# A change to a kernel

A Trainium2 kernel in raw Bass. Each change is traced through the code before it is run; then its result is given, and at the end why.

## The inputs

From the reference program:

~~~python
D_MODEL = 1024
BATCH = 1
SEQ = 256
DEPTH = 2
HEAD_DIM = 64
MOBA_HEADS = 8
SB_HEADS = 8
MOBA_WIDTH = MOBA_HEADS * HEAD_DIM
SB_WIDTH = SB_HEADS * HEAD_DIM
ATTN_IN = 3 * (MOBA_WIDTH + SB_WIDTH)
ATTN_OUT = MOBA_WIDTH + SB_WIDTH
MOBA_BLOCK = 256
MOBA_TOPK = 3
MOBA_Q_CHUNK = 32
SB_Q_BLOCK = 128
ROPE_THETA = 500000.0
ROPE_DIMS = HEAD_DIM // 4
GDN_HEADS = 8
GDN_HEAD_DIM = 128
GDN_WIDTH = GDN_HEADS * GDN_HEAD_DIM
GDN_IN = 4 * GDN_WIDTH + 2 * GDN_HEADS
GDN_CONV = 4
GDN_CHUNK = 64
FFN_HIDDEN = -(-8 * D_MODEL // (3 * 256)) * 256
N_EVEN = (DEPTH + 1) // 2
N_ODD = DEPTH // 2
EPS = 1e-6
CTX_LEN = 256
GRID_W = 64
D_FF = 2816
N_MOD = 9
D_MIX = 1024
F_GROUPS = 4
F_GROUP_DIM = 64
F_W = F_GROUPS * F_GROUP_DIM
CONV_HEADS = 4
CONV_HEAD_DIM = 64
CONV_W = CONV_HEADS * CONV_HEAD_DIM
CONV_K = 3
MLA_HEADS = 8
QK_NOPE = 64
QK_ROPE = 32
V_DIM = 64
Q_LORA = 384
KV_LORA = 256
MLA_OUT = MLA_HEADS * V_DIM
ROPE_BASE = 10000.0
AXIS_ROPE = QK_ROPE // 2
Q_BLOCK = 128
def setup_inputs(seed=0):
    out = dict(first_inputs(seed))
    for name, value in second_inputs(seed + 1).items():
        if name != "x":
            out[name + "_2"] = value
    return out
def setup_inputs(seed=0):
    import zlib
    import numpy as np
    out = dict(_drawn_inputs(seed))
    spreads = {}
    factors = {'norm_mix_g': 2.749,
     'gdn_norm_g': 4.95,
     'ctx_2': 3.817,
     'ffn1_norm_2': 8.0,
     'mix_norm_2': 5.676,
     'q_norm_2': 38.927,
     'kv_norm_2': 41.057,
     'ffn2_norm_2': 42.153,
     'final_norm_2': 8.129}
    for name, (base, spread) in spreads.items():
        noise = np.random.default_rng([zlib.crc32(name.encode()), seed]).standard_normal(out[name].shape)
        drawn = base * np.exp(spread * noise) if base else spread * noise
        out[name] = jnp.asarray(drawn.astype(out[name].dtype))
    for name, factor in factors.items():
        out[name] = (out[name] * factor).astype(out[name].dtype)
    return out
~~~

## The kernel

This version passes the check below. Parts that the changes do not touch are left out, as marked.

~~~python
from contextlib import ExitStack
import numpy as np
import concourse.bass as bass
from concourse import mybir
F32 = mybir.dt.float32
F32R = mybir.dt.float32r
I32 = mybir.dt.int32
ACT = mybir.ActivationFunctionType
ALU = mybir.AluOpType
AX_X = mybir.AxisListType.X
P = 128
D = 1024
# ... lines 13 to 265 left out
def build(nc, dram, out, stages):
# ... lines 267 to 270 left out
    with ExitStack() as stack:
# ... lines 272 to 419 left out
        def event(name):
            if name not in done:
                done[name] = sem(name)
            return done[name]
# ... lines 424 to 1107 left out
                                           in1=(ssq if q else rstd)[:, cols(c)], op0=ALU.mult, op1=ALU.mult).then_inc(event("latent_scaled"), 1)
        def latent_lo(dve, layer, k):
            _, dst, c = latent_parts(2 - layer)[k]
            n = 10 * layer + k
            dve.wait_ge(event("latent_hi"), n + 1)
            nc.vector.tensor_tensor(lat_lo[:, dst, cols(c)], tmp[:, n % 4], lat_hi[:, dst, cols(c)].bitcast(F32), ALU.subtract).then_inc(event("lat_written"), 1)
        def convolved_rows(dve, layer, f):
            V = nc.vector
            tokens = (2 - layer) * T
            tap = lambda n: vec[:, vec_at["conv_w_2"] + 6 * layer + 2 * n + f:vec_at["conv_w_2"] + 6 * layer + 2 * n + f + 1]
            u, y = proj2[:, 4 + f, 0:tokens], cv[:, f, 0:tokens]
            link(dve, V.tensor_tensor(u, u, proj2[:, 6 + f, 0:tokens], ALU.mult), "dve")
            link(dve, V.tensor_scalar(y, u, tap(1), None, ALU.mult), "dve")
            for n, to, of in ((0, 1, 0), (2, 0, 1)):
                for c in streams(tokens):
                    a = y[:, c * T + to:c * T + to + T - 1]
                    last = V.scalar_tensor_tensor(out=a, in0=u[:, c * T + of:c * T + of + T - 1], scalar=tap(n), in1=a, op0=ALU.mult, op1=ALU.add)
                link(dve, last, "dve")
        def conv_gated(layer, f):
            y = cv[:, f, 0:(2 - layer) * T]
            nc.vector.tensor_tensor(y, y, proj2[:, 2 + f, 0:(2 - layer) * T], ALU.mult).then_inc(event("conv_mixed"), 1)
        def mixer_step_vector(dve, lin, t):
            V = nc.vector
            layer = lin.weight[1]
            at_, n_s, g0 = MIXER_STEPS[layer], 2 - layer, lin.g0 - lin.more["first"]
            n = n_s * T
            if t == 2:
                dve.wait_ge(event("latents_squared"), 5 * layer + 2)
                V.tensor_tensor(ssq[:, 0:n], sq[:, 0, 0:n], sq[:, 1, 0:n], ALU.add).then_inc(event("latents_added"), 1)
            if t == 3:
                dve.wait_ge(event("latents_squared"), 5 * layer + 3)
                dve.wait_ge(event("latents_added"), 3 * layer + 1)
                V.tensor_tensor(ssq[:, 0:n], ssq[:, 0:n], sq[:, 0, 0:n], ALU.add).then_inc(event("latents_added"), 1)
            if t == at_["kv"] + 2:
                dve.wait_ge(event("latents_squared"), 5 * layer + 5)
                V.tensor_tensor(rstd[:], sq[:, 0, :], sq[:, 1, :], ALU.add).then_inc(event("latents_added"), 1)
            for k in range(*at_["parts"].get(t - 1, (0, 0))):
                latent_lo(dve, layer, k)
            if t == min(at_["parts"]):
                dve.wait_ge(s_h, lin.h_need)
            for k in range(*at_["parts"].get(t, (0, 0))):
                latent_scaled(dve, layer, k)
            if t == at_["rope"]:
                dve.wait_ge(event("k_rotated"), layer + 1)
                link(dve, V.tensor_tensor(tmp2[:], ps[:, 7, 0:T], const("sin2"), ALU.mult), "dve")
                link(dve, V.tensor_tensor(proj2[:, 13, 0:T], proj2[:, 13, 0:T], const("cos2"), ALU.mult), "dve")
                V.tensor_tensor(proj2[:, 13, 0:T], proj2[:, 13, 0:T], tmp2[:], ALU.add).then_inc(event("k_roped"), 1)
            if t == 10:
                dve.wait_ge(s_evac, g0 + t)
                convolved_rows(dve, layer, 0)
            if t == 11:
                dve.wait_ge(s_evac, g0 + t)
                conv_gated(layer, 0)
            if t == 13:
                dve.wait_ge(s_evac, g0 + t)
                convolved_rows(dve, layer, 1)
        def mixer_vector(dve, st):
            V = nc.vector
            layer, n_s = st[1], 2 - st[1]
            hi, lo = mixed_rows(st)
            dve.wait_ge(s_evac, tiles_before(st))
            conv_gated(layer, 1)
            dve.wait_ge(event("conv_mixed"), 2 * layer + 2)
            def conv_lo(f):
                dve.wait_ge(event("conv_hi"), 2 * layer + f + 1)
                return V.tensor_tensor(lo[:, 2 + f, 0:n_s * T], cv[:, f, 0:n_s * T], hi[:, 2 + f, 0:n_s * T].bitcast(F32), ALU.subtract)
            conv_lo(0)
            for i in range(2 * n_s):
                dve.wait_ge(event("mixed_hi"), 4 * layer + i + 1)
                last = V.tensor_tensor(lo[:, i % 2, cols(i // 2)], ps[:, 4 + i, 0:T], hi[:, i % 2, cols(i // 2)].bitcast(F32), ALU.subtract)
            last.then_inc(event("mixed_lo"), 1)
            conv_lo(1).then_inc(s_h, 4 * n_s)
        def mla_units(st):
            units = [(h, 0, 0, 2 * T) for h in range(HEADS)]
            return units + ([(h, T, T, T) for h in range(HEADS)] if st[1] == 0 else [])
        def mla_base(st):
            return 0 if st[1] == 0 else 16
        def rotate_query(pe, lin, h):
            L = lin.weight[1]
            pe.wait_ge(s_evac, lin.g0 + h + 1)
# ... lines 1188 to 1194 stand in the diff
            pe.wait_ge(s_evac, lin.g0 + h + 1)
            if h >= 2:
                pe.wait_ge(event("v_tok2_written"), 8 * L + h - 1)
            for t in range(4):
                last = nc.tensor.transpose(ps[:, 4 + h % 2, t * P:(t + 1) * P], kv[:, h, t * P:(t + 1) * P], ident)
            last.then_inc(event("v2_turned"), 1)
        def values_taken(act, L, h):
            act.wait_ge(event("v2_turned"), 8 * L + h + 1)
            v = ps[:, 4 + h % 2, :].rearrange("p (t n) -> p t n", t=4)[:, :, DH:P]
            nc.scalar.copy(v_tok2[:, :, h * DH:(h + 1) * DH], v).then_inc(event("v_tok2_written"), 1)
            nc.scalar.copy(kv[DH:MLA_QK, h, :], proj2[DH:MLA_QK, 13, :]).then_inc(event("keys_whole"), 1)
# ... lines 1206 to 1211 stand in the diff
            for h in range(HEADS):
                q = qh[r, h, 0:T]
                pool.wait_ge(event("q_rotated"), 8 * L + h + 1)
                nc.gpsimd.tensor_tensor(q, q, const("cos2")[r], ALU.mult).then_inc(event("q_cos_part"), 1)
        def query_roped(dve, L, h):
            r = slice(DH, MLA_QK)
            q = qh[r, h, 0:T]
            dve.wait_ge(event("q_sin_part"), 8 * L + h + 1)
            dve.wait_ge(event("q_cos_part"), 8 * L + h + 1)
            nc.vector.tensor_tensor(q, q, rot2[r, h % 2], ALU.add).then_inc(event("q_roped"), 1)
        def score_bank(st, i, t):
            return (tiles_before(st) + 2 * (i % 2) + t) % RING
        def mla_scores(pe, st, i):
            units, b0, L = mla_units(st), mla_base(st), mixer_base(st)
            h, q0, k0, nk = units[i]
            if i < 2:
                pe.wait_ge(event("q_roped"), 8 * L + 8)
                pe.wait_ge(s_evac, tiles_before(st) - 2 + 2 * i)
            else:
                pe.wait_ge(event("mla_exps"), b0 + i - 1)
            if i < HEADS:
                pe.wait_ge(event("keys_whole"), 8 * L + h + 1)
            for t in range(NT):
                last = nc.tensor.matmul(ps[:, score_bank(st, i, t), 0:nk], qh[0:MLA_QK, h, q0 + t * P:q0 + (t + 1) * P], kv[0:MLA_QK, h, k0:k0 + nk],
                                        start=True, stop=True)
            last.then_inc(event("mla_scores"), 1)
        def mixed_halves(lin):
            i = stages.index(lin)
            return i > 0 and not isinstance(stages[i - 1], Linear) and stages[i - 1][0] == "mla"
        def mla_tensor(pe, st, tile):
            mm, tr = nc.tensor.matmul, nc.tensor.transpose
            units, b0, L = mla_units(st), mla_base(st), mixer_base(st)
            i = stages.index(st)
            kv_lin, out_lin = stages[i - 1], stages[i + 1]
            turn_values(pe, kv_lin, 6)
            mla_scores(pe, st, 1)
            turn_values(pe, kv_lin, 7)
            def middle(i):
                _, _, _, nk = units[i]
                pe.wait_ge(event("mla_probs"), b0 + i + 1)
                if i == 0:
                    pe.wait_ge(event("v_tok2_written"), 8 * L + 8)
                if i >= 1:
                    pe.wait_ge(event("mla_copied_act"), b0 + i)
                    pe.wait_ge(event("mla_copied_dve"), b0 + i)
                for t in range(NT):
                    for k in range(nk // P):
                        last = tr(ps[:, 4 + t, k * P:(k + 1) * P], p2[:, i % 2, t, k * P:(k + 1) * P], ident)
                last.then_inc(event("mla_turned"), 1)
            def pair_values(b):
                pe.wait_ge(event("mla_copied_act"), b0 + 2 * b + 2)
                pe.wait_ge(event("mla_copied_dve"), b0 + 2 * b + 2)
                if b >= 2:
                    pe.wait_ge(s_h, st[2] + b - 1)
                _, _, k0, nk = units[2 * b]
                for k in range(nk // P):
                    for i in (2 * b, 2 * b + 1):
                        h = units[i][0]
                        r = slice((i % 2) * DH, (i % 2 + 1) * DH)
                        last = mm(ps[r, 6 + b % 2, 0:T], v_tok2[:, k0 // P + k, h * DH:(h + 1) * DH], pt2[:, i % 3, k], start=(k == 0), stop=(k == nk // P - 1))
                last.then_inc(event("mla_pair"), 1)
            def mixed_part(j):
                pe.wait_ge(event("mla_exps"), b0 + n - 1 + j // 2)
                tile(out_lin, j, lambda k: (s_h, st[2]), range(KD // 2))
            n = len(units)
            for i in range(1, n + 2):
                if i + 1 < n:
                    mla_scores(pe, st, i + 1)
                if i == n + 1:
                    mixed_part(2)
                if i >= 3 and i % 2:
                    pair_values((i - 3) // 2)
                if n - 1 <= i < n + 1:
                    mixed_part(i - n + 1)
                if i < n + 1:
                    middle(i - 1)
            mixed_part(3)
        def mla_scalar(act, st):
            units, b0, L = mla_units(st), mla_base(st), mixer_base(st)
            n = len(units)
# ... lines 1292 to 1298 left out
            values_taken(act, L, HEADS - 3)
            act.wait_ge(s_tile, tiles_before(st))
            exps(0)
            values_taken(act, L, HEADS - 2)
            values_taken(act, L, HEADS - 1)
# ... lines 1304 to 2172 left out
~~~

## The check

Each version is built for the chip and then run in the instruction-level simulator with its race detector on. The run must end, and the outputs must be finite and agree with the reference within bounds. A version can fail by a data race, a semaphore race, a deadlock, NaN or inf, wrong values, a read of memory that it has not written, or a refusal by the build. The simulator fills memory that was never written with NaN and refuses most reads of bytes that still belong to an earlier tile.

## Change 1, to the kernel above

~~~diff
--- before.py
+++ after.py
@@ -1188,7 +1188,7 @@
             if h == 0:
                 pe.wait_ge(event("mixed_lo"), L + 1)
             if h >= 2:
-                pe.wait_ge(event("q_roped"), 8 * L + h - 1)
+                pe.wait_ge(event("q_sin_part"), 8 * L + h - 1)
             nc.tensor.matmul(ps[:, 6 + h % 2, 0:T], const("swap2")[0:MLA_QK], qh[0:MLA_QK, h, 0:T], start=True, stop=True).then_inc(event("q_rotated"), 1)
         def turn_values(pe, lin, h):
             L = lin.weight[1]
@@ -1206,6 +1206,8 @@
         def query_sin_part(dve, L, h):
             r = slice(DH, MLA_QK)
             dve.wait_ge(event("q_rotated"), 8 * L + h + 1)
+            if h >= 2:
+                dve.wait_ge(event("q_roped"), 8 * L + h - 1)
             nc.vector.tensor_tensor(rot2[r, h % 2], ps[r, 6 + h % 2, 0:T], const("sin2")[r], ALU.mult).then_inc(event("q_sin_part"), 1)
         def query_cos_parts(pool, L):
             r = slice(DH, MLA_QK)
~~~

### Trace

1. Hunk 1, `rotate_query` on the tensor queue: for `h >= 2` the wait moves from `q_roped` to `q_sin_part`, with the same count `8 * L + h - 1`. It guards the matmul into `ps[:, 6 + h % 2, 0:T]`, which reads `qh[0:MLA_QK, h, 0:T]`. Hunk 2, `query_sin_part` on the vector queue: for `h >= 2` a wait on `q_roped >= 8 * L + h - 1` is added before the write of `rot2[r, h % 2]`. No operand, shape, bank or increment changes.

2. Counts first. `query_sin_part(L, h)` gives one increment, so after head h the semaphore stands at 8L+h+1. Head h-2 therefore leaves 8L+h-1.
 - L=0: h=2 waits for 1 (head 0), h=5 for 4 (head 3), h=7 for 6 (head 5).
 - L=1: h=2 waits for 9 (head 0 of that layer), h=7 for 14.

 `q_roped` also rises once per head, so the new vector wait names the rope add of head h-2.

3. Can the matmul of head h overwrite its PSUM bank too early? Heads 0, 2, 4, 6 use bank 6 and heads 1, 3, 5, 7 use bank 7. The bank's printed reader in this chain is `query_sin_part`, through `ps[r, 6 + h % 2, 0:T]`. `query_roped` reads `qh` and `rot2` and touches no PSUM. The increment sits on the reading instruction itself, which the Trainium skill's PSUM page says fires on completion. For h=4, the wait for 3 means head 2's read of bank 6 is over. While head 3's sine part reads bank 7, head 4 writes bank 6, so the banks differ. The new wait covers the bank hazard.

4. Is `rot2` still safe? Head h writes slot h%2, last read by `query_roped(h-2)`. Formerly `q_rotated` of head h carried that order, because the tensor queue had waited on `q_roped`. After hunk 1 it carries only the sine part of h-2. Hunk 2 restores the missing link directly: for h=2 the vector queue waits for `q_roped >= 1`, the add on head 0, before writing slot 0. For h=7 it waits for 6, the add on head 5, before writing slot 1. This write-after-read is ordered by a semaphore and does not lean on queue order.

5. Could the added wait block its own engine? The vector queue itself raises `q_roped`, so `query_roped(h-2)` has to stand ahead of `query_sin_part(h)` there. The call sites are left out. In the old code, however, `query_sin_part(h)` waited for `q_rotated` of h, whose matmul waited for `q_roped` of h-2. Had that add been queued behind the sine part, the old version would have hung in a cycle. Since it ran, the add is ahead.
 - Trip h=2: matmul 0 is done, Pool multiplies head 0, the sine part of 0 is done, `query_roped` of 0 raises `q_roped` to 1, and sine part 2 goes.

 The tensor queue now waits on an earlier event than before, so no new cycle forms.

6. What else did the removed tensor wait carry? It carried completion of Pool's cosine product and of the rope add for head h-2. Both write `qh[r, h-2, 0:T]`. The tensor reader of that result is `mla_scores`, which for `i < 2` keeps `pe.wait_ge(event("q_roped"), 8 * L + 8)`, so all eight heads are final before the first score matmul; later units follow on that queue. `rotate_query(h)` reads only head h, and Pool's write to that head waits for its `q_rotated`. `turn_values` reads `kv` and writes banks 4 and 5, disjoint from `qh`, `rot2` and banks 6 and 7.

7. Heads 0 and 1 take neither altered wait. Their entry into banks 6 and 7 stays behind `mixed_lo >= L + 1` at h=0, with h=1 later on the same queue. For L=1, reuse of `rot2` follows the L=0 scores, which waited for `q_roped >= 8`, so heads 6 and 7 had been added.

8. Can different increments meet a wait? In the printed lines `q_sin_part` is raised only by the vector sine instruction and `q_roped` only by the vector add, each at one step per head. The thresholds are unambiguous. Both names already existed, so no semaphore is added.

9. Weighing: no fault is found. The riskiest access is the write of `rot2[r, h % 2]` for h >= 2, now that the matmul can run ahead; `dve.wait_ge(event("q_roped"), 8 * L + h - 1)` closes it. Unprinted code relying on the old transitive order is the remaining risk. The forecast is a pass.

Verdict before the run: it passes the check (chance of passing: 94 in 100).

### Result

The version passed the check. It also gave the right result on a Trainium2 chip.

## Why change 1 passed

A near version failed with a data race:

~~~text
RaceCondition: Single-core race (core 0)
WRITE(rot2_105) without proper synchronization with prior op READ(rot2_105) which is DVE instruction #1661, but this WRITE is only synchronized with DVE instructions through #1658.
Prior Instruction I-25324 : DVE TensorTensor wait:S[q_cos_part]>=1 out=[dt.float32@qh_102_set+262144:[[4096, 32], [1, 256]]] in=[dt.float32@qh_102_set+262144:[[4096, 32], [1, 256]], dt.float32@rot2_105_set+32768:[[512, 32], [1, 256]]] op=AluOpType.add  update:S[q_roped]++1
[cut]
~~~

From that version to this one:

~~~diff
--- before.py
+++ after.py
@@ -1207,4 +1207,6 @@
             r = slice(DH, MLA_QK)
             dve.wait_ge(event("q_rotated"), 8 * L + h + 1)
+            if h >= 2:
+                dve.wait_ge(event("q_roped"), 8 * L + h - 1)
             nc.vector.tensor_tensor(rot2[r, h % 2], ps[r, 6 + h % 2, 0:T], const("sin2")[r], ALU.mult).then_inc(event("q_sin_part"), 1)
         def query_cos_parts(pool, L):
~~~

The easiest thing to break was the reuse of `rot2[r, h % 2]`. Head h's sine part overwrites the slot that `query_roped` of head h-2 reads. Before the change the order came through the tensor queue: the matmul of head h waited for `q_roped`, and the vector queue then waited for that matmul's `q_rotated`. Moving the matmul's wait to `q_sin_part` cuts that route, since a sine part says nothing about the add that follows it.

The added `dve.wait_ge(event("q_roped"), 8 * L + h - 1)` restores the order directly. The near version differs only by lacking it, and its message names this pair: a write of `rot2_105` against the read by the add I-25324, which waits on `q_cos_part` and raises `q_roped`. The write was synchronized only through DVE instruction #1658, while the read was #1661. The message thus shows that the checker does not accept the vector queue's own order as completion; the rule comes from the message.

The moved wait still guards the PSUM bank: in the printed chain `query_sin_part` is its reader. The scores keep their wait for `8 * L + 8`.

The trace in hindsight. The forecast was right. Step 4 decided it: it found that hunk 1 drops the order on `rot2` and that hunk 2 restores it, and refused to lean on queue order, which the near version's message bears out. Recounted, h=2 waits for 1 and h=7 for 6 at L=0, and 9 and 14 at L=1, as step 2 says. Step 5 rested on unprinted call sites, inferring their order from the passing version; the run, which ended, settles that doubt. Step 9's open doubt, unprinted code relying on the old order, is settled for the checker by the pass; the reported chip run gave the right result too, though it does not prove every timing safe.

To carry over. When a wait on another engine is moved to an earlier event, list every buffer whose reuse it ordered transitively, including same-engine reuse such as a two-slot scratch, and check that a wait, direct or transitive, or an explicit drain now covers each.
